# A change to a kernel

A Trainium2 kernel in Tile. Each change is traced through the code before it is run; then its result is given, and at the end why.

## The inputs

From the reference program:

~~~python
D_MODEL = 1024
BATCH = 1
SEQ = 128
DEPTH = 1
DEC_BATCH = 1
DEC_SEQ = 1024
PAST_LEN = 128
GRID_W = 64
N_DIR = 2
RWKV_HEADS = 8
RWKV_HEAD_DIM = 64
RWKV_WIDTH = RWKV_HEADS * RWKV_HEAD_DIM
DECAY_LORA = 64
ICLR_LORA = 64
GATE_LORA = 128
MLSTM_HEADS = 4
MLSTM_HEAD_DIM = 128
MLSTM_WIDTH = MLSTM_HEADS * MLSTM_HEAD_DIM
MLSTM_CHUNK = 64
D_FF = 2816
RMS_EPS = 1e-6
RWKV_GN_EPS = 64e-5
MLSTM_GN_EPS = 1e-5
DECAY_SCALE = 0.606531
RWKV_COLS = 3 * RWKV_WIDTH + N_DIR * DECAY_LORA + N_DIR * ICLR_LORA + GATE_LORA
MLSTM_COLS = 4 * MLSTM_WIDTH + 2 * N_DIR * MLSTM_HEADS
GATE_COLS = 2 * D_MODEL
IN_COLS = RWKV_COLS + MLSTM_COLS + GATE_COLS
kernel_name = 'bidir_rwkv7_mlstm_prefix_dit_step'
_first_inputs = setup_inputs
_narrow_inputs = setup_inputs
~~~

The reference program's inputs, by name, type and shape:

~~~text
x_prompt: float32 [1, 128, 1024]
x_sample: float32 [1, 1024, 1024]
c: float32 [1, 1024]
state_rwkv: float32 [1, 1, 2, 8, 64, 64]
state_mlstm_C: float32 [1, 1, 2, 4, 128, 128]
state_mlstm_n: float32 [1, 1, 2, 4, 128]
state_mlstm_m: float32 [1, 1, 2, 4]
c_ctx: float32 [1024]
ada_w: float32 [1, 1024, 6144]
ada_b: float32 [1, 6144]
norm_g: float32 [1, 4, 1024]
w_in: float32 [1, 1024, 6032]
rwkv_mu: float32 [1, 1920]
rwkv_w0: float32 [1, 2, 512]
rwkv_w_up: float32 [1, 2, 64, 512]
rwkv_a0: float32 [1, 2, 512]
rwkv_a_up: float32 [1, 2, 64, 512]
rwkv_g_up: float32 [1, 128, 512]
rwkv_kk_scale: float32 [1, 512]
rwkv_k_a: float32 [1, 512]
rwkv_r_k: float32 [1, 8, 64]
rwkv_lnx_g: float32 [1, 512]
rwkv_lnx_b: float32 [1, 512]
mlstm_conv: float32 [1, 3, 3, 1024]
mlstm_gate_b: float32 [1, 2, 2, 4]
mlstm_gn_g: float32 [1, 512]
w_branch_rwkv: float32 [1, 512, 1024]
w_branch_mlstm: float32 [1, 512, 1024]
w_out: float32 [1, 1024, 1024]
ffn_up: float32 [1, 1024, 5632]
ffn_conv: float32 [1, 3, 3, 2816]
ffn_conv_b: float32 [1, 2816]
ffn_down: float32 [1, 2816, 1024]
~~~

## The kernel

This version passes the check below. Parts that the changes do not touch are left out, as marked.

~~~python
from contextlib import ExitStack
import numpy as np
import concourse.bass as bass
import concourse.tile as tile
from concourse import mybir
F32 = mybir.dt.float32
F32R = mybir.dt.float32r
AF = mybir.ActivationFunctionType
ALU = mybir.AluOpType
PSUM = bass.MemoryType.PSUM
DRAM = bass.MemoryType.DRAM
T = 1152
NB = 9
G3 = 384
D = 1024
LC = 64
NCH = 18
DECAY = 0.606531
DFF = 2816
NFB = 22
BIG = 1.0e30
PARAM_ROWS = [
# ... lines 23 to 41 left out
def tile_kernel(tc, A, O, dbg=None, stop=None):
    with ExitStack() as ctx:
        _body(tc, ctx, A, O, dbg or {}, stop)
def _body(tc, ctx, A, O, dbg, stop):
# ... lines 46 to 51 left out
    dpool = ctx.enter_context(tc.tile_pool(name="dram", bufs=1, space=DRAM))
    def dram(name, shape):
        if name in dbg:
            return dbg[name]
        return dpool.tile(list(shape), F32, name=name)
    def pool(name, bufs, stack=None):
        return (stack or ctx).enter_context(tc.tile_pool(name=name, bufs=bufs))
# ... lines 59 to 62 left out
    def banks(**kw):
        pst[0].close()
        pst[0] = ExitStack()
        for nm, n in kw.items():
            rings[nm] = pst[0].enter_context(tc.tile_pool(name=nm, bufs=n, space=PSUM))
    def psg(shape, name="pg"):
        return rings["pg"].tile(shape, F32, tag="pg", name=name)
    def pss(shape, name="ps"):
        return rings["ps"].tile(shape, F32, tag="ps", name=name)
    def psf(shape, name="pf"):
        return rings["pf"].tile(shape, F32, tag="pf", name=name)
    ctx.callback(lambda: pst[0].close())
    banks(pg=3, ps=5)
    def xrows(b):
        return A["x_prompt"][0] if b == 0 else A["x_sample"][0][128 * (b - 1):128 * b]
# ... lines 78 to 97 left out
    wp = pool("wp", 2)
# ... lines 99 to 104 left out
    cr = crp.tile([128, 8, 2], F32, name="cr")
# ... lines 106 to 108 left out
    def load_x(b):
        xt = xp.tile([128, D], F32, name="xt", tag="xt", bufs=NB)
        dma(xt, xrows(b))
        xts.append(xt)
    ident = cst.tile([128, 128], F32, name="ident")
# ... lines 114 to 116 left out
    sel = cst.tile([128, 2], F32, name="sel")
# ... lines 118 to 121 left out
    eps6 = cst.tile([128, 1], F32, name="eps6")
    gp.memset(eps6, 1e-6)
    mhalf = cst.tile([128, 8], F32, name="mhalf")
    gp.memset(mhalf, -0.5)
    par = cst.tile([128, 512], F32, name="par")
    off = {}
    prow = pool("prow", 1, st0)
    def load_params(b0, b1, dma_, row):
# ... lines 130 to 132 left out
        for item in PARAM_ROWS:
# ... lines 134 to 137 left out
            ap = A[nm]
            ax = " ".join(f"a{i}" for i in range(len(ap.shape)))
            src = ap.rearrange(f"{ax} -> ({ax})").rearrange("(b p) -> b p", p=128)
            off[nm] = pos
# ... lines 142 to 154 left out
    load_params(0, 1, pdma, prow.tile([128, 128], F32, name="prow"))
    prow2 = prow.tile([128, 384], F32, name="prow2")
    def P(nm, i=0, n=1):
        return par[:, off[nm] + i:off[nm] + i + n]
    ones = cst.tile([128, 128], F32, name="ones")
    gp.memset(ones, 1.0)
    blk = cst.tile([128, 128], F32, name="blk")
# ... lines 162 to 164 left out
    msk = cst.tile([128, 2, 128], F32, name="msk")
# ... lines 166 to 174 left out
    AS = [actp.tile([128, 2, 8, G3], F32R, name=f"act{g}") for g in range(3)]
    modT = cst.tile([128, 48, 2], F32, name="modT")
    sc = cst.tile([128, 8, 32], F32, name="sc")
# ... lines 178 to 180 left out
    def mod_cols(c0, n, na, aw_, rowpool, ps_):
        rows = []
        for c in range(c0, c0 + n, 512):
# ... lines 184 to 192 left out
            row = rowpool.tile([128, m], F32, name="mrow", tag="mrow", bufs=1 if n == 384 else 2)
# ... lines 194 to 202 left out
    def ng(i):
        return P("norm_g", 8 * i, 8).unsqueeze(2).to_broadcast([128, 8, 2])
    def make_scale(name, blk0, i, plus):
        t_ = cst.tile([128, 8, 2], F32, name=name)
        v.scalar_tensor_tensor(t_, modT[:, blk0:blk0 + 8, :], plus, ng(i), op0=ALU.add, op1=ALU.mult)
        return t_
    sc1 = cst.tile([128, 8, 2], F32, name="sc1")
    sh1 = modT[:, 0:8, :]
    wa2 = A["ada_w"][0][:, 0:2 * D].rearrange("(p k) (a n) -> p k a n", k=8, a=2)
    def mods1(f):
        aw = awp.tile([128, 8, 2, 128], F32, name="aw")
        dma(aw, wa2[:, :, :, 128 * f:128 * f + 128])
        pm = pss([128, 256], "pmod")
        for k in range(8):
            j = 32 * (k % 4)
            pe.matmul(pm[j:j + 32], sc[:, k, :], aw[:, k].rearrange("p a n -> p (a n)"), start=(k < 4),
                      stop=(k >= 4), tile_position=(0, j))
        row = crp.tile([128, 256], F32, name="mrow", tag="mrow", bufs=3)
        s.activation(row, pm, AF.Copy)
        return row
    def mods1b(f, row):
        pt = pss([128, 2, 2], "pmt")
        for j in range(2):
            pe.matmul(pt[:, j, :], row[:, 128 * j:128 * j + 128], sel, start=True, stop=True)
        v.tensor_tensor(modT[:, f:f + 9:8, :], pt, par[:, off["ada_b"] + f:off["ada_b"] + f + 9:8].unsqueeze(2)
                        .to_broadcast([128, 2, 2]), op=ALU.add)
        v.scalar_tensor_tensor(sc1[:, f, :], modT[:, 8 + f, :], 1.0, P("norm_g", f).to_broadcast([128, 2]),
                               op0=ALU.add, op1=ALU.mult)
    def rstd_of(src, dst, eps, n):
        s.activation(dst, src, AF.Sqrt, bias=eps[:src.shape[0]], scale=1.0 / n)
        v.reciprocal(dst, dst)
    ssx = crp.tile([128, NB], F32, name="ssx")
    def norm_x(g):
        g3 = slice(3 * g, 3 * g + 3)
        for b in range(3 * g, 3 * g + 3):
            sq = xp.tile([128, D], F32, name="sq", tag="sq", bufs=2)
            if g == 1:
                v.scalar_tensor_tensor(sq, xts[b], 1.0, xts[b], op0=ALU.mult, op1=ALU.mult,
                                       accum_out=ssx[:, b:b + 1])
            else:
                s.activation(sq, xts[b], AF.Square, accum_out=ssx[:, b:b + 1])
        rstd_of(ssx[:, g3], ssx[:, g3], eps6, D)
        for b in range(3 * g, 3 * g + 3):
            v.tensor_scalar(xts[b], xts[b], ssx[:, b:b + 1], None, op0=ALU.mult)
    def mod_x(g, fs=range(8)):
        for f in fs:
# ... lines 249 to 252 left out
            hf = xp.tile([128, 3, 128], F32, name="hf0", tag="hf0", bufs=4)
# ... lines 254 to 268 left out
    def stage():
        return zst.tile([128, T], F32, name="zraw", tag="zraw")
    nsplit = [0]
    def split_w(srcs, nk, ncol, pool_=None, tag="w", bufs=2):
        raw = wp.tile([128, nk, ncol], F32, name="wraw", tag="wlo", bufs=4)
        n = nk // len(srcs)
        for i, src in enumerate(srcs):
            (dma if nsplit[0] < 3 else wdma)(raw[:, n * i:n * i + n], src)
        nsplit[0] += 1
        if pool_ is None:
            hi = wp.tile([128, nk, ncol], F32R, name="whi", tag="whi", bufs=2)
            lo = wp.tile([128, nk, ncol], F32R, name="wlo", tag="wlo", bufs=4)
        else:
            hi = pool_.tile([128, nk, ncol], F32R, name="whi", tag=tag + "hi", bufs=bufs)
            lo = pool_.tile([128, nk, ncol], F32R, name="wlo", tag=tag + "lo", bufs=bufs)
        s.activation(hi, raw, AF.Copy)
        v.tensor_tensor(lo, raw, hi.bitcast(F32), op=ALU.subtract)
        return hi, lo
    def kp(src):
        return src.rearrange("(k p) n -> p k n", p=128)
    PARTS = ((0, 0), (0, 1), (1, 0))
    def mm_split(out, wt, at, nk):
        i, last = 0, 3 * nk - 1
        for (hw, ha) in PARTS:
            for k in range(nk):
                pe.matmul(out, wt(hw, k), at(ha, k), start=(i == 0), stop=(i == last))
                i += 1
    def gemm_part(w2, g, evac, ncol=128, nk=8, ps_=None):
        pt = (ps_ or psg)([128, G3])
        mm_split(pt[:ncol], lambda h, k: w2[h][:, k, :], lambda h, k: AS[g][:, h, k, :], nk)
        evac(g, pt)
    def gemm_block(src, evac, nk=8, ncol=128, ps_=None):
        w2 = split_w([kp(src)], nk, ncol)
        for g in range(3):
            gemm_part(w2, g, evac, ncol, nk, ps_)
    w_in = A["w_in"][0]
    WL = cst.tile([128, 2, NCH, 4], F32, name="WL")
    hmu = cst.tile([128, 15], F32, name="hmu")
    omu = cst.tile([128, 15], F32, name="omu")
    v.tensor_scalar(hmu, P("rwkv_mu", 0, 15), 0.5, None, op0=ALU.mult)
    v.tensor_scalar(omu, P("rwkv_mu", 0, 15), -1.0, 1.0, op0=ALU.mult, op1=ALU.add)
    oka = cst.tile([128, 4], F32, name="oka")
    SEG = ((0, 128), (128, T))
    def zr_evac(i, raw, dst):
        def evac(g, pt):
            s.activation(raw[:, G3 * g:G3 * g + G3], pt, AF.Copy)
            s.activation(dst[:, G3 * g:G3 * g + G3], pt, AF.Identity, scale=omu[:, i:i + 1])
        return evac
    def zr_shift(i, raw, dst):
        for a, b in SEG:
            v.scalar_tensor_tensor(dst[:, a + 1:b], raw[:, a:b - 1], hmu[:, i:i + 1], dst[:, a + 1:b],
                                   op0=ALU.mult, op1=ALU.add)
            v.scalar_tensor_tensor(dst[:, a:b - 1], raw[:, a + 1:b], hmu[:, i:i + 1], dst[:, a:b - 1],
                                   op0=ALU.mult, op1=ALU.add)
    def zr_block(i, dst):
        raw = stage()
        gemm_block(w_in[:, 128 * i:128 * i + 128], zr_evac(i, raw, dst))
        zr_shift(i, raw, dst)
    rows = [mods1(0)]
    for b in range(3):
        load_x(b)
    rws = [xp.tile([128, T], F32, name=f"raw{i}") for i in (12, 13)]
    twd, zad = stage(), stage()
    first = [(split_w([kp(w_in[:, 128 * i:128 * i + 128])], 8, 128), zr_evac(i, raw, x))
             for i, raw, x in zip((12, 13), rws, (twd, zad))]
    rows.append(mods1(1))
    norm_x(0)
    pts = [psg([128, G3]) for _ in first]
    for f in range(9):
        if f == 4:
            norm_x(1)
        if f == 6:
            norm_x(2)
        if f < 8:
            mods1b(f, rows[f])
            mod_x(0, [f])
        if f < 6:
            rows.append(mods1(f + 2))
        if f == 0:
            for b in range(3, 6):
                load_x(b)
        if f == 2:
            for b in range(6, NB):
                load_x(b)
        if f == 0:
            continue
        for (w2, _), pt in zip(first, pts):
            for i, (hw, ha) in enumerate(PARTS):
                pe.matmul(pt, w2[hw][:, f - 1, :], AS[0][:, ha, f - 1, :], start=(f == 1 and i == 0),
                          stop=(f == 8 and i == 2))
    for (_, ev), pt in zip(first, pts):
        ev(0, pt)
    for g in range(1, 3):
        mod_x(g)
        for w2, ev in first:
            gemm_part(w2, g, ev)
    load_params(1, 4, pdma, prow2)
    for i, raw, x in zip((12, 13), rws, (twd, zad)):
        zr_shift(i, raw, x)
    st0.close()
    if "hT" in dbg:
        for g in range(3):
            for q in range(2):
                dma(dbg["hT"][q, :, :, G3 * g:G3 * g + G3], AS[g][:, q].bitcast(F32))
    if stop == "h":
        return
    stp = ExitStack()
    pp = pool("prep", 1, stp)
    tp = pool("prept", 2, stp)
    sp = pool("sol", 1, stp)
    qap = pool("qacc", 1, stp)
    rst = pp.tile([128, 6, LC], F32, name="rst")
    gp.memset(rst, 1.0)
    gp.memset(rst[:, :, 0:1], 0.0)
    def stack(x, name):
        xs = []
        for d in range(2):
            r, q = slice(64 * d, 64 * d + 64), slice(64 - 64 * d, 128 - 64 * d)
            xd = pp.tile([128, T], F32R, name=f"{name}{d}")
            s.activation(xd[r], x[r], AF.Copy)
            v.tensor_tensor(xd[q], x[r], xd[r].bitcast(F32), op=ALU.subtract)
            xs.append(xd)
        return xs
    v.tensor_scalar(oka, P("rwkv_k_a", 0, 4), -1.0, 1.0, op0=ALU.mult, op1=ALU.add)
    s.activation(twd, twd, AF.Tanh)
    twd = stack(twd, "twd")
    zad = stack(zad, "zad")
    sgd = stage()
    zr_block(14, sgd)
    s.activation(sgd, sgd, AF.Sigmoid)
    adma(sgdd, sgd)
    def solve(r, d, e, spare=None):
        NI = 96
        q = slice(NI * r, NI * r + NI)
        edma = pdma if e is gp else dma
        Lf = sp.tile([NI, 1024], F32, name="La", tag="L", bufs=3)
        Xf = sp.tile([NI, 1024], F32, name="Lb", tag="L", bufs=3) if spare is None else spare[:NI, :1024]
        edma(Lf, Ad[d, q])
        L = Lf.rearrange("n (j i) -> n j i", i=32)
        X = Xf.rearrange("n (i c) -> n i c", c=32)
        e.memset(Xf, 0.0)
        e.memset(Xf[:, 0:1024:33], 1.0)
        tmp = sp.tile([NI, 256], F32, name="tmp", tag="tmp", bufs=2)
        for j in range(31) if d == 0 else range(31, 0, -1):
            i, c = (slice(j + 1, 32), slice(0, j + 1)) if d == 0 else (slice(0, j), slice(j, 32))
            n, m = i.stop - i.start, c.stop - c.start
            t3 = tmp[:, 0:n * m].rearrange("q (i c) -> q i c", c=m)
            e.tensor_tensor(t3, L[:, j, i].unsqueeze(2).to_broadcast([NI, n, m]),
                            X[:, j:j + 1, c].to_broadcast([NI, n, m]), op=ALU.mult)
            e.tensor_tensor(X[:, i, c], X[:, i, c], t3, op=ALU.subtract)
        edma(Xnd[d, q], Xf)
        e.tensor_copy(Lf.rearrange("n (s t) -> n s t", t=32), X.rearrange("n t s -> n s t"))
        edma(Xtd[d, q], Lf)
    NZ0, NZ1 = 3, 3
    def zg(f, ps_=None):
        sg = stage()
        def evac(g, pt):
            s.activation(sg[:, G3 * g:G3 * g + G3], pt, AF.Tanh, scale=0.5)
        gemm_block(w_in[:, 3984 + 128 * f:4112 + 128 * f], evac, ps_=ps_)
        adma(sgz[f], sg)
    def zm_gates(_):
        gt = stage()
        gb = pp.tile([16, 1], F32, name="gb")
        dma(gb, A["mlstm_gate_b"].rearrange("l a d h -> (l a d h)").unsqueeze(1))
        def evac(g, pt):
            s.activation(gt[:16, G3 * g:G3 * g + G3], pt[:16], AF.Identity, bias=gb)
        gemm_block(w_in[:, 3968:3984], evac, ncol=16)
        adma(gtd, gt[:16])
    def zm_o(f):
        so = stage()
        def evac(g, pt):
            s.activation(so[:, G3 * g:G3 * g + G3], pt, AF.Sigmoid)
        gemm_block(w_in[:, 3456 + 128 * f:3584 + 128 * f], evac)
        adma(sod[:, :, f, :].rearrange("b p t -> p b t"), so.rearrange("p (b t) -> p b t", t=128))
    def zm_v(f):
        vf = stage()
        def evac(g, pt):
            s.activation(vf[:, G3 * g:G3 * g + G3], pt, AF.Copy)
        gemm_block(w_in[:, 2944 + 128 * f:3072 + 128 * f], evac)
        vs = stage()
        for q in range(3):
            pt = pss([128, 3, 128], "ptvm")
            for j in range(3):
                b = 3 * q + j
                pe.transpose(pt[:, j, :], vf[:, 128 * b:128 * b + 128], ident)
            s.activation(vs[:, G3 * q:G3 * q + G3], pt.rearrange("p a b -> p (a b)"), AF.Copy)
        adma(vmd[:, :, f, :].rearrange("b p t -> p b t"), vs.rearrange("p (b t) -> p b t", t=128))
    def zm_qk(f):
        raw = stage()
        acc = qap.tile([128, T], F32, name="qacc")
        def evac(g, pt):
            s.activation(raw[:, G3 * g:G3 * g + G3], pt, AF.Copy)
            s.activation(acc[:, G3 * g:G3 * g + G3], pt, AF.Copy, scale=P("mlstm_conv", 8 * 4 + f))
        gemm_block(w_in[:, 1920 + 128 * f:2048 + 128 * f], evac)
        conv_taps(v, raw, acc, lambda t: P("mlstm_conv", 8 * t + f))
        s.activation(acc, acc, AF.Silu)
        adma(qkd[:, :, f, :].rearrange("b p t -> p b t"), acc.rearrange("p (b t) -> p b t", t=128))
    FILL = [[(zm_o, 0), (zm_qk, 0), (zm_gates, 0), (zm_qk, 1)],
            [(zm_o, 1), (zm_qk, 2), (zm_v, 0), (zm_qk, 3)],
            [(zm_o, 2), (zm_qk, 4), (zm_v, 1), (zm_qk, 5)],
            [(zm_o, 3), (zm_qk, 6), (zm_v, 2), (zm_qk, 7), (zm_v, 3), (zg, 0), (zg, 1), (zg, 2)]]
    for p in range(4):
        pc = slice(128 * p, 128 * p + 128)
        wraw = stage()[:, 0:512]
        wup = [pp.tile([128, 4, 128], F32R, name=f"wup{i}", tag=f"wup{i}") for i in range(2)]
        for i, nm in enumerate(("rwkv_w_up", "rwkv_a_up")):
            for h in range(2):
                dma(wraw[64 * h:64 * h + 64, 256 * i:256 * i + 256].rearrange("r (d c) -> r d c", d=2),
                    A[nm][0][:, :, pc].rearrange("d r c -> r d c"))
        wraw = wraw.rearrange("p (a c) -> p a c", c=128)
        s.activation(wup[0], wraw, AF.Copy)
        v.tensor_tensor(wup[1], wraw, wup[0].bitcast(F32), op=ALU.subtract)
        kt = pp.tile([128, T], F32, name="kt", tag="kt")
        zr_block(4 + p, kt)
        rt = pp.tile([128, T], F32, name="rt", tag="rt")
        zr_block(p, rt)
        vt = pp.tile([128, T], F32, name="vt", tag="vt")
        zr_block(8 + p, vt)
        kk = pp.tile([128, T], F32, name="kk", tag="kk")
        sq = pp.tile([128, T], F32, name="sqk", tag="zmisc")
        s.activation(sq, kt, AF.Square, scale=P("rwkv_kk_scale", p))
        for g in range(3):
            gs = slice(G3 * g, G3 * g + G3)
            pt = pss([128, G3], "ptss")
            pe.matmul(pt, blk, sq[:, gs], start=True, stop=True)
            v.tensor_scalar(kk[:, gs], pt, 1e-24, None, op0=ALU.max)
        s.activation(kk, kk, AF.Ln)
        s.activation(kk, kk, AF.Exp, scale=-0.5)
        v.scalar_tensor_tensor(kk, kt, P("rwkv_kk_scale", p), kk, op0=ALU.mult, op1=ALU.mult)
        kds = pp.tile([128, T], F32, name="kds", tag="kds")
        rf = rst.rearrange("p c t -> p (c t)")
        for d in range(2):
            Am = pp.tile([128, NCH, LC], F32, name="Am", tag="zmisc")
            cs_ = pp.tile([128, T], F32, name="cs", tag="cs")
            at_ = pp.tile([128, T], F32, name="at", tag="at")
            for g in range(3):
                gs = slice(G3 * g, G3 * g + G3)
                pt = pss([128, G3], "ptw")
                for i in range(2):
                    pe.matmul(pt, wup[i][:, d], twd[d][:, gs], start=(i == 0), stop=(i == 1))
                s.activation(cs_[:, gs], pt, AF.Sigmoid, bias=P("rwkv_w0", 4 * d + p))
                pt = pss([128, G3], "pta")
                for i in range(2):
                    pe.matmul(pt, wup[i][:, 2 + d], zad[d][:, gs], start=(i == 0), stop=(i == 1))
                s.activation(at_[:, gs], pt, AF.Sigmoid, bias=P("rwkv_a0", 4 * d + p))
            for g in range(3):
                gs = slice(G3 * g, G3 * g + G3)
                cg = slice(6 * g, 6 * g + 6)
                csf = cs_[:, gs]
                if d == 0:
                    v.tensor_tensor_scan(csf, rf, csf, 0.0, ALU.mult, ALU.add)
                else:
                    v.tensor_tensor_scan(csf[:, ::-1], rf, csf[:, ::-1], 0.0, ALU.mult, ALU.add)
                cs, at, r3, kk3, k3, kd = (x[:, gs].rearrange("p (c t) -> p c t", t=LC)
                                           for x in (cs_, at_, rt, kk, kt, kds))
                KR = tp.tile([128, 6, 2, LC], F32, name="KR", tag="KR")
                BK = tp.tile([128, 6, 2, LC], F32, name="BK", tag="BK")
                s.activation(KR[:, :, 1, :], cs, AF.Exp, scale=-DECAY)
                s.activation(cs, cs, AF.Exp, scale=DECAY)
                e0 = LC - 1 if d == 0 else 0
                f0 = 0 if d == 0 else LC - 1
                v.tensor_copy(WL[:, d, cg, p:p + 1], KR[:, :, 1, e0:e0 + 1])
                v.tensor_copy(KR[:, :, 0, f0:f0 + 1], kk3[:, :, f0:f0 + 1])
                if d == 0:
                    v.tensor_tensor(KR[:, :, 0, 1:LC], kk3[:, :, 1:LC], KR[:, :, 1, 0:LC - 1], op=ALU.mult)
                else:
                    v.tensor_tensor(KR[:, :, 0, 0:LC - 1], kk3[:, :, 0:LC - 1], KR[:, :, 1, 1:LC], op=ALU.mult)
                v.tensor_tensor(KR[:, :, 1, :], KR[:, :, 1, :], r3, op=ALU.mult)
                kx = kd if d == 0 else BK[:, :, 1, :]
                v.tensor_scalar(kx, at, P("rwkv_k_a", p), oka[:, p:p + 1], op0=ALU.mult, op1=ALU.add)
                v.tensor_tensor(kx, kx, k3, op=ALU.mult)
                v.tensor_tensor(BK[:, :, 0, :], at, kk3, op=ALU.mult)
                v.tensor_tensor(BK[:, :, 0, :], BK[:, :, 0, :], cs, op=ALU.mult)
                if d == 1:
                    v.tensor_tensor(kd, kd, kx, op=ALU.add)
                v.tensor_tensor(BK[:, :, 1, :], kx, cs, op=ALU.mult)
                dma(KRd[d, cg, p].rearrange("c k n -> k c n"), KR.rearrange("p c x t -> p c (x t)"))
                dma(BKd[d, cg, p, 0:64].rearrange("c k n -> k c n"), BK[0:64].rearrange("p c x t -> p c (x t)"))
                for x in range(2):
                    dma(BKd[d, cg, p, 64:128, 64 * x:64 * x + 64].rearrange("c k n -> k c n"),
                        BK[64:128, :, 1 - x, :])
                pt = pss([128, 6, LC], "ptA")
                for c in range(6):
                    for h in range(2):
                        hr = slice(64 * h, 64 * h + 64)
                        pe.matmul(pt[hr, c, :], BK[hr, c, 0, :], KR[hr, c, 0, :], start=True, stop=True)
                s.activation(Am[:, cg, :], pt, AF.Copy)
            dst = Ad[d, 72 * p:72 * p + 72].rearrange("(c h b) (s t) -> c h b s t", c=NCH, h=2, b=2, s=32)
            for h in range(2):
                for b in range(2):
                    r0 = 64 * h + 32 * b
                    dma(dst[:, h, b].rearrange("c s t -> s c t"), Am[r0:r0 + 32, :, 32 * b:32 * b + 32])
            if p == 3 and d == 1:
                solve(2, d, v, pp.tile([128, T], F32, name="Lb", tag="kk"))
            elif p > 0:
                solve(p - 1, d, gp)
            if d == 0:
                fill = iter(FILL[p])
                fn, f = next(fill)
                fn(f)
        vst = pp.tile([128, NB, 128], F32, name="vst", tag="zmisc")
        for q in range(3):
            pt = pss([128, 3, 128], "ptv")
            for j in range(3):
# ... lines 573 to 587 left out
    if stop in ("prep", "sol"):
        return
    banks(pg=2, ps=3, pf=3)
    mpc = ExitStack()
    yhp = pool("yh", 1, mpc)
    ysum = yhp.tile([128, NCH, 4, 64], F32, name="ysum", tag="yh")
# ... lines 594 to 596 left out
    TTs = [[ysp.tile([128, 4, 2, LC], F32, name=f"TT{d}{i}") for i in range(2)] for d in range(2)]
    ABs = [ysp.tile([128, 4, 2, LC], F32, name=f"AB{i}") for i in range(3)]
# ... lines 599 to 607 left out
    def new_suv(d, c):
        suv = cp.tile([128, 2, 2, 4, LC], F32, name="suv", tag=f"suv{d}", bufs=2)
        for h in range(2):
            r = slice(64, 128) if h == 0 else slice(0, 64)
            src = Vd[h, c * LC:c * LC + LC].rearrange("t p n -> t (p n)")
            dma(suv[r, h].rearrange("t x p n -> t x (p n)"), src.unsqueeze(1).to_broadcast([64, 2, 4 * LC]))
        return suv
    def init_state(d, latent, suv):
# ... lines 616 to 619 left out
        st = cp.tile([128, 4, 64], F32, name="st0", tag="sn")
# ... lines 621 to 629 left out
    def front(d, c):
        KA = cp.tile([128, 4, 2, 128], F32, name="KA", tag="KA", bufs=3)
# ... lines 632 to 634 left out
        BK = cp.tile([128, 4, 128], F32, name="BKs", tag="BKs", bufs=3)
        dma(BK, BKd[d, c].rearrange("p k n -> k p n"))
        TT = TTs[d][c % 2]
        XN = cp.tile([128, 4, 32], F32, name="XN", tag="XN", bufs=3)
# ... lines 639 to 652 left out
        AB = ABs[nstep[0] % 3]
        A0 = cp.tile([128, 4, 32], F32, name="A0", tag="A0")
# ... lines 655 to 667 left out
        BT = cp.tile([128, 4, 128], F32, name="BT", tag="BT")
        s.activation(BT, pt, AF.Copy)
        pt = psf([128, 4, 32], "pmh")
        HT = cp.tile([128, 4, 32], F32, name="HT", tag="HT")
# ... lines 672 to 689 left out
    def back(d, c, fr, suv, suv_next):
        KA, AB, BT, TT = fr
# ... lines 692 to 696 left out
        Pm = cp.tile([128, 4, LC], F32, name="Pm", tag="Pm")
# ... lines 698 to 705 left out
        py = pss([128, 4, LC], "pY")
# ... lines 707 to 721 left out
        sn = cp.tile([128, 4, LC], F32, name="sn", tag="sn")
# ... lines 723 to 729 left out
    def finish_ctx(d, sn):
        pt = pss([128, 4, 64], "pfs")
        for p in range(4):
            for h in range(2):
                hr = slice(64 * h, 64 * h + 64)
                pe.matmul(pt[hr, p, :], sn[hr, p, :], ident[hr, hr], start=True, stop=True)
        so = cp.tile([128, 4, 64], F32, name="so", tag="sn")
        v.tensor_copy(so, pt)
        dma(O["s_rwkv"][0, 0, d].rearrange("(p h) i j -> (h i) p j", h=2), so)
    gup = rp.tile([128, 512], F32, name="gup", bufs=1)
    dma(gup, A["rwkv_g_up"][0])
    def rpost(b):
        bs = slice(128 * b, 128 * b + 128)
        y = ysum[:, 2 * b:2 * b + 2].rearrange("t c p n -> t (c p) n")
        sgd = rp.tile([128, 128], F32, name="sgd2", tag="sgd2", bufs=2)
        dma(sgd, sgdd[:, bs])
        bon = rp.tile([128, 4, 128], F32, name="bon", tag="bon")
        dma(bon, bond[:, :, bs].rearrange("p c t -> c p t"))
        mu = rp.tile([128, 8], F32, name="ymu", tag="ymu", bufs=2)
        v.tensor_reduce(mu, y, axis=mybir.AxisListType.X, op=ALU.add)
        v.tensor_scalar(mu, mu, -1.0 / 64, None, op0=ALU.mult)
        sq = rp.tile([128, 64], F32, name="sqy", tag="sqy")
        va = rp.tile([128, 8], F32, name="yva", tag="yva", bufs=2)
# ... lines 753 to 765 left out
        yt = rp.tile([128, 4, 128], F32, name="yt", tag="yt")
# ... lines 767 to 775 left out
    for latent, order in ((False, [0, 1]), (True, list(range(2, NCH)))):
        for i in range(len(order)):
            for d in range(2):
                o = order if d == 0 else order[::-1]
                steps.append((d, o[i], latent, i == 0, o[i + 1] if i + 1 < len(o) else None))
    AHEAD = 2
    POST = {10: 0, 28: 4, 30: 5, 32: 3, 34: 6, 35: 2}
# ... lines 783 to 785 left out
    for n, (d, c, latent, first, cn) in enumerate(steps):
        while nf < min(n + AHEAD, len(steps)):
            fr[nf] = front(*steps[nf][:2])
            nf += 1
# ... lines 790 to 805 left out
    mbig = mg.tile([128, 2, 128], F32, name="mbig")
# ... lines 807 to 813 left out
    gT = [mg.tile([128, 128], F32, name=f"gT{i}") for i in range(3)]
    decb = mg.tile([128, 72], F32, name="decb")
    gi = mg.tile([128, 128], F32, name="gi")
    gf = mg.tile([128, 128], F32, name="gf")
# ... lines 818 to 822 left out
    lf = mg.tile([128, 128], F32, name="lf")
# ... lines 824 to 827 left out
    bb = mg.tile([128, 128], F32, name="bb")
    gg = mg.tile([128, 128], F32, name="gg")
    GG = mg.tile([128, 128], F32, name="GG")
    zz = mg.tile([128, 128], F32, name="zz")
    gp.memset(zz, 0.0)
    bG = mg.tile([128, 2], F32, name="bG")
    for d in range(2):
# ... lines 835 to 843 left out
        rr = mg.tile([4, NB, 2], F32, name=f"rr{d}")
        dma(rr, red[d].rearrange("(h c) x -> h c x", c=NB))
        mm = mg.tile([4, NB + 2], F32, name=f"mm{d}")
        m0 = mg.tile([4, 1], F32, name=f"m0{d}")
        dma(m0, A["state_mlstm_m"][0, 0, d].unsqueeze(1))
        mpv = mg.tile([4, NB], F32, name=f"mpv{d}")
# ... lines 850 to 861 left out
    mc = mg.tile([128, 1], F32, name="mc")
# ... lines 863 to 865 left out
    mx = mg.tile([128, 1], F32, name="mx")
    v.tensor_tensor(mx, mc, bG[:, 1:2], op=ALU.max)
    Ms = mg.tile([128, 128], F32, name="Ms")
    v.tensor_scalar(Ms, GG, mc, None, op0=ALU.max)
    em = mg.tile([128, 128], F32, name="em")
    v.tensor_tensor(em, bb, Ms, op=ALU.add)
    s.activation(em, em, AF.Exp, scale=-1.0)
    it = mg.tile([128, 128], F32, name="it")
    s.activation(it, Ms, AF.Exp, scale=-1.0, bias=mc)
    wj = mg.tile([128, 128], F32, name="wj")
    v.tensor_scalar(wj, gg, mx, None, op0=ALU.subtract)
    s.activation(wj, wj, AF.Exp)
    dc = mg.tile([128, 1], F32, name="dc")
    v.tensor_tensor(dc, mc, mx, op=ALU.subtract)
    s.activation(dc, dc, AF.Exp)
    for d in range(2):
        r = slice(64 * d, 64 * d + 36)
        dma(Mrd[0, d], Ms[r])
        dma(Mrd[1, d], it[r])
        dma(dcd[d].unsqueeze(1), dc[r])
    for t_, o in zip((gg, em, wj), gT):
        pt = pss([128, 128], "pgt")
        pe.transpose(pt, t_, ident)
        v.tensor_copy(o, pt)
    dma(decb, dcd.rearrange("d r -> (d r)").unsqueeze(0).to_broadcast([128, 72]))
    if stop == "yr":
        mpc.close()
        return
    SCL = 128.0 ** -0.5
    with tc.tile_pool(name="ms", bufs=2) as mp:
        hsum = yhp.tile([128, NB, 4, 128], F32, name="hsum", tag="yh")
        seen = set()
        def cidx(d, c):
            return 64 * d + c
        def cols(t_, d, c):
            return t_[:, 64 * d:64 * d + 36].rearrange("p (h c) -> p h c", c=NB)[:, :, c]
        def mchunk(d, c, CN):
            qk = mp.tile([128, 8, 128], F32, name="qk", tag="qk")
            dma(qk, qkd[c])
            vx = mp.tile([128, 4, 130], F32, name="vx", tag="vx")
            dma(vx[:, :, 0:128], vmd[c])
            gp.memset(vx[:, :, 128:129], 1.0)
            MI = mp.tile([128, 2, 4, 128], F32, name="MI", tag="MI")
            for x in range(2):
                src = Mrd[x, d].rearrange("(h c) t -> h c t", c=NB)[:, c, :]
                dma(MI[:, x], src.unsqueeze(0).to_broadcast([128, 4, 128]))
            dm = mp.tile([128, 4, 128], F32, name="dm", tag="dm")
            for h in range(4):
                v.scalar_tensor_tensor(dm[:, h, :], MI[:, 0, h, :], cols(gT[0], d, c)[:, h:h + 1], mbig[:, d, :],
                                       op0=ALU.subtract, op1=ALU.max)
            s.activation(dm, dm, AF.Exp, scale=-1.0)
            v.scalar_tensor_tensor(MI[:, 1], qk[:, 0:4, :], SCL, MI[:, 1], op0=ALU.mult, op1=ALU.mult)
            pp_ = psf([128, 4, 128], "pmP")
            for h in range(4):
                pe.matmul(pp_[:, h, :], qk[:, 4 + h, :], qk[:, h, :], start=True, stop=True)
            v.scalar_tensor_tensor(dm, pp_, SCL, dm, op0=ALU.mult, op1=ALU.mult)
            pk = psf([128, 4, 128], "pmk")
            for h in range(4):
                pe.transpose(pk[:, h, :], qk[:, 4 + h, :], ident)
            kw = mp.tile([128, 4, 128], F32, name="kw", tag="kw")
            for h in range(4):
                s.activation(kw[:, h, :], pk[:, h, :], AF.Copy, scale=cols(gT[2], d, c)[:, h:h + 1])
            CN2 = mp.tile([128, 4, 130], F32, name="CN", tag=f"CN{d}")
            gp.tensor_tensor(CN2[:, :, 0:129], CN[:, :, 0:129],
                             decb[:, 36 * d:36 * d + 36].rearrange("p (h c) -> p h c", c=NB)[:, :, c]
                             .unsqueeze(2).to_broadcast([128, 4, 129]), op=ALU.mult)
            for q in range(2):
                pn = pss([128, 2, 130], "pmN")
                for j in range(2):
                    h = 2 * q + j
                    pe.matmul(pn[:, j, 0:129], dm[:, h, :], vx[:, h, 0:129], start=True, stop=False)
                    pe.matmul(pn[:, j, 0:129], MI[:, 1, h, :], CN[:, h, 0:129], start=False, stop=True)
                den = mp.tile([128, 2], F32, name="den", tag="den")
                v.tensor_tensor(den, pn[:, :, 128], cols(gT[1], d, c)[:, 2 * q:2 * q + 2], op=ALU.max)
                v.scalar_tensor_tensor(den, pn[:, :, 128], -1.0, den, op0=ALU.mult, op1=ALU.max)
                v.reciprocal(den, den)
                hs = hsum[:, c, 2 * q:2 * q + 2, :]
                rb = den.unsqueeze(2).to_broadcast([128, 2, 128])
                if c not in seen:
                    for j in range(2):
                        s.activation(hs[:, j, :], pn[:, j, 0:128], AF.Copy, scale=den[:, j:j + 1])
                else:
                    ht = mp.tile([128, 2, 128], F32, name="ht", tag="ht")
                    v.tensor_tensor(ht, pn[:, :, 0:128], rb, op=ALU.mult)
                    gp.tensor_tensor(hs, hs, ht, op=ALU.add)
                pc = pss([128, 2, 130], "pmC")
                for j in range(2):
                    h = 2 * q + j
                    pe.matmul(pc[:, j, 0:129], kw[:, h, :], vx[:, h, 0:129], start=True, stop=True)
                v.tensor_tensor(CN2[:, 2 * q:2 * q + 2, 0:129], pc[:, :, 0:129], CN2[:, 2 * q:2 * q + 2, 0:129],
                                op=ALU.add)
            seen.add(c)
            return CN2
        def mfinish(c):
            h3 = hsum[:, c]
            mu = mf.tile([128, 4], F32, name="mu", tag="mu")
            v.tensor_reduce(mu, h3, axis=mybir.AxisListType.X, op=ALU.add)
            v.tensor_scalar(mu, mu, -1.0 / 128, None, op0=ALU.mult)
            sq = mf.tile([128, 4, 128], F32, name="sqm", tag="sqm")
            va = mf.tile([128, 4], F32, name="va", tag="va")
            for h in range(4):
                s.activation(sq[:, h, :], h3[:, h, :], AF.Square, bias=mu[:, h:h + 1], accum_out=va[:, h:h + 1])
            v.tensor_scalar(va, va, 1.0 / 128, 1e-5, op0=ALU.mult, op1=ALU.add)
            gp.tensor_tensor(va, va, mhalf[:, 0:4], op=ALU.pow)
            for h in range(4):
                v.tensor_scalar(h3[:, h, :], h3[:, h, :], mu[:, h:h + 1], va[:, h:h + 1], op0=ALU.add, op1=ALU.mult)
            so = mf.tile([128, 4, 128], F32, name="som", tag="sqm")
            dma(so, sod[c])
            pt = psf([128, 4, 128], "pmf")
            for h in range(4):
                pe.transpose(pt[:, h, :], h3[:, h, :], ident)
            for h in range(4):
                v.scalar_tensor_tensor(so[:, h, :], pt[:, h, :], P("mlstm_gn_g", h), so[:, h, :],
                                       op0=ALU.mult, op1=ALU.mult)
            dma(ymd[:, :, 128 * c:128 * c + 128].rearrange("h p t -> p h t"), so)
        fin, F1 = [], 1
        for latent in (False, True):
            CNs = []
            for d in range(2):
                CN = mp.tile([128, 4, 130], F32, name="CN", tag=f"CN{d}")
                if not latent:
                    gp.memset(CN, 0.0)
                else:
                    cn = mf.tile([128, 4, 128], F32, name="cn0", tag="sqm")
                    dma(cn, A["state_mlstm_C"][0, 0, d].rearrange("h v k -> v h k"))
                    nr = mf.tile([4, 128], F32, name="nr0", tag="nr0")
                    dma(nr, A["state_mlstm_n"][0, 0, d])
                    pt = pss([128, 4, 128], "pmi")
                    for h in range(4):
                        pe.transpose(pt[:, h, :], cn[:, h, :], ident)
                    v.tensor_copy(CN[:, :, 0:128], pt)
                    pt = pss([128, 4], "pmi2")
                    pe.transpose(pt, nr, ident[0:4, 0:4])
                    v.tensor_copy(CN[:, :, 128], pt)
                CNs.append(CN)
            for i in range(8 if latent else 1):
                for d in range(2):
                    c = 0 if not latent else (1 + i if d == 0 else 8 - i)
                    done = c in seen
                    CNs[d] = mchunk(d, c, CNs[d])
                    if done:
                        fin.append(c)
                    if len(fin) > F1:
                        mfinish(fin.pop(0))
            if not latent:
                for d in range(2):
                    pt = pss([128, 4, 128], "pmo")
                    for h in range(4):
                        pe.transpose(pt[:, h, :], CNs[d][:, h, 0:128], ident)
                    co = mf.tile([128, 4, 128], F32, name="co", tag="sqm")
                    v.tensor_copy(co, pt)
                    dma(O["s_C"][0, 0, d].rearrange("h v k -> v h k"), co)
                    pt = pss([4, 128], "pmo2")
                    pe.transpose(pt, CNs[d][:, :, 128], ident)
                    no = mf.tile([4, 128], F32, name="no", tag="nr0")
                    v.tensor_copy(no, pt)
                    dma(O["s_n"][0, 0, d], no)
        while fin:
            mfinish(fin.pop(0))
    if stop == "ym":
        mpc.close()
        return
    for f in range(NZ0, 16 - NZ1):
        zg(f)
    mpc.close()
    with tc.tile_pool(name="br", bufs=1) as bp, tc.tile_pool(name="brl", bufs=2) as bl:
        ys = [bp.tile([128, 2, 4, T], F32R, name="y2" + nm) for nm in "mr"][::-1]
        def load_y(y2, src, dma_):
            for k in range(4):
                yt = stage()
                dma_(yt, src[k])
                s.activation(y2[:, 0, k], yt, AF.Copy)
                v.tensor_tensor(y2[:, 1, k], yt, y2[:, 0, k].bitcast(F32), op=ALU.subtract)
        load_y(ys[0], yrd, pdma)
        for f in range(16 - NZ1, 16):
            zg(f, pss)
        load_y(ys[1], ymd, dma)
        banks(pg=5, ps=3)
        wb = (A["w_branch_rwkv"][0], A["w_branch_mlstm"][0])
        for f in range(8):
            w2 = split_w([kp(w[:, 128 * f:128 * f + 128]) for w in wb], 8, 128)
            mod_cols(128 * (16 + 3 * f), 384, 128,
                     lambda: stage()[:, 0:D].rearrange("p (k n) -> p k n", k=8), bl, pss)
            sgs = []
            for i in range(2):
                t_ = bl.tile([128, T], F32, name=f"sg{i}", tag="sg", bufs=3)
                dma(t_, sgz[8 * i + f])
                sgs.append(t_)
            for g in range(3):
                gs = slice(G3 * g, G3 * g + G3)
                for i in range(2):
                    pt = psg([128, G3], "pbr")
                    mm_split(pt, lambda h, k: w2[h][:, 4 * i + k, :], lambda h, k: ys[i][:, h, k, gs], 4)
                    v.scalar_tensor_tensor(sgs[i][:, gs], sgs[i][:, gs], 1.0, pt, op0=ALU.add, op1=ALU.mult)
                m = sgs[0][:, gs]
                gp.tensor_tensor(m, m, sgs[1][:, gs], op=ALU.add)
                s.activation(AS[g][:, 0, f, :], m, AF.Copy, scale=0.5)
                v.scalar_tensor_tensor(AS[g][:, 1, f, :], m, 0.5, AS[g][:, 0, f, :].bitcast(F32),
                                       op0=ALU.mult, op1=ALU.subtract)
    zsc.close()
    sc2 = make_scale("sc2", 32, 2, 1.0)
    g1 = make_scale("g1", 16, 1, 0.0)
    sh2 = modT[:, 24:32, :]
    if stop == "merged":
        for g in range(3):
            for q in range(2):
                dma(dbg["mT"][q, :, :, G3 * g:G3 * g + G3], AS[g][:, q].bitcast(F32))
        return
    def modulate(pool, xh, b, scale, shift, AS):
        g, o = divmod(b, 3)
        c = 0 if b == 0 else 1
        for q in range(2):
            pt = pss([128, 4, 128], "ptx")
            for j in range(4):
                f = 4 * q + j
                pe.transpose(pt[:, j, :], xh[:, 128 * f:128 * f + 128], ident)
            hf = pool.tile([128, 4, 128], F32, name="hf", tag="hf")
            for j in range(4):
                f = 4 * q + j
                if b == NB - 1 and j % 2:
                    s.activation(hf[:, j, :], pt[:, j, :], AF.Identity, scale=scale[:, f, c:c + 1],
                                 bias=shift[:, f, c:c + 1])
                else:
                    v.tensor_scalar(hf[:, j, :], pt[:, j, :], scale[:, f, c:c + 1], shift[:, f, c:c + 1],
                                    op0=ALU.mult, op1=ALU.add)
            hi = AS[g][:, 0, 4 * q:4 * q + 4, 128 * o:128 * o + 128]
            lo = AS[g][:, 1, 4 * q:4 * q + 4, 128 * o:128 * o + 128]
            s.activation(hi, hf, AF.Copy)
            (v if b == NB - 1 else gp).tensor_tensor(lo, hf, hi.bitcast(F32), op=ALU.subtract)
    def bcast_rows(row, pool, src):
        rows = []
        for c in range(2):
            dst = row(c)
            dg = pool.tile([128, 2, 4, 128], F32, name="dg", tag="wlo", bufs=4)
            for q in range(2):
                pt = psg([128, 4, 128], "pbc")
                v.tensor_tensor(dg[:, q], ident.unsqueeze(1).to_broadcast([128, 4, 128]),
                                src[:, 4 * q:4 * q + 4, c:c + 1].to_broadcast([128, 4, 128]), op=ALU.mult)
                pe.matmul(pt, ones, dg[:, q], start=True, stop=True)
                v.tensor_copy(dst[:, 512 * q:512 * q + 512], pt.rearrange("p a b -> p (a b)"))
            rows.append(dst)
        return rows
    with tc.tile_pool(name="wo", bufs=1) as wop, tc.tile_pool(name="wot", bufs=2) as wt:
        gr = None
        wo2 = [split_w([A["w_out"][0][128 * k:128 * k + 128].unsqueeze(1)], 1, D, wop, f"wo{k}", 1) for k in range(8)]
        def wo_mm(pts, blocks):
            for k in range(8):
                for b in blocks:
                    g, o = divmod(b, 3)
                    for q in range(2):
                        for i, (ha, hw) in enumerate(((0, 0), (0, 1), (1, 0))):
                            pe.matmul(pts[b][q], AS[g][:, ha, k, 128 * o:128 * o + 128],
                                      wo2[k][hw][:, 0, 512 * q:512 * q + 512], start=(k == 0 and i == 0),
                                      stop=(k == 7 and i == 2))
        for blocks in ((0, 1),) + tuple((b,) for b in range(2, NB)):
            pts = {b: [psg([128, 512], "pwo") for q in range(2)] for b in blocks}
            wo_mm(pts, blocks)
            if gr is None:
                gr = bcast_rows(lambda c: wop.tile([128, D], F32, name=f"grow{c}"), wp, g1)
            for b in blocks:
                c = 0 if b == 0 else 1
                ob = wt.tile([128, D], F32, name="ob", tag="wox")
                xt = wt.tile([128, D], F32, name="xt2", tag="xt2")
                dma(xt, xrows(b))
                ss = wt.tile([128, 2], F32, name="sso", tag="sso")
                for q in range(2):
                    pt = pts[b][q]
                    s.activation(ob[:, 512 * q:512 * q + 512], pt, AF.Square, accum_out=ss[:, q:q + 1])
                    v.tensor_tensor(ob[:, 512 * q:512 * q + 512], pt, gr[c][:, 512 * q:512 * q + 512], op=ALU.mult)
                rs = wt.tile([128, 1], F32, name="rso", tag="rso")
                v.tensor_tensor(rs, ss[:, 0:1], ss[:, 1:2], op=ALU.add)
                rstd_of(rs, rs, eps6, D)
                v.scalar_tensor_tensor(xt, ob, rs, xt, op0=ALU.mult, op1=ALU.add)
                dma(x1d[b], xt)
                s2 = wt.tile([128, 1], F32, name="s2o", tag="s2o")
                s.activation(ob, xt, AF.Square, accum_out=s2)
                rstd_of(s2, s2, eps6, D)
                v.tensor_scalar(ob, xt, s2, None, op0=ALU.mult)
                modulate(wt, ob, b, sc2, sh2, AS)
    if "h2T" in dbg:
        for g in range(3):
# ... lines 1147 to 1151 left out
    NG = 2
    with tc.tile_pool(name="fa", bufs=1) as fa:
        acc = fa.tile([128, NB, D], F32, name="facc")
        with tc.tile_pool(name="ff", bufs=NG + 1) as fp, tc.tile_pool(name="fc", bufs=1) as fc, \
                tc.tile_pool(name="wd", bufs=NG + 1) as wdp:
            uas = {}
            def up_act(i):
                raw = fc.tile([128, T], F32, name="uraw", tag="uraw")
                ua = fc.tile([128, T], F32, name="ua", tag="ua")
                def evac(g, pt):
                    gs = slice(G3 * g, G3 * g + G3)
                    s.activation(raw[:, gs], pt, AF.Copy)
                    s.activation(ua[:, gs], pt, AF.Identity, scale=P("ffn_conv", 22 * 4 + i),
                                 bias=P("ffn_conv_b", i))
                gemm_block(up[:, 128 * i:128 * i + 128], evac)
                conv_taps(v, raw, ua, lambda t: P("ffn_conv", 22 * t + i))
                s.activation(ua, ua, AF.Silu)
                uas[i] = ua
            def up_val(i):
                ua = uas.pop(i)
                f2 = fp.tile([128, 2, T], F32R, name="f2", tag="f2")
                def evac(g, pt):
                    gs = slice(G3 * g, G3 * g + G3)
                    v.tensor_tensor(ua[:, gs], pt, ua[:, gs], op=ALU.mult)
                    s.activation(f2[:, 0, gs], ua[:, gs], AF.Copy)
                    v.tensor_tensor(f2[:, 1, gs], ua[:, gs], f2[:, 0, gs].bitcast(F32), op=ALU.subtract)
                gemm_block(up[:, DFF + 128 * i:DFF + 128 * i + 128], evac)
                return f2
            def out_norm(b):
                sq = fc.tile([128, D], F32, name="sq3", tag="uraw")
                ss = fa.tile([128, 2], F32, name="ss3", tag="ss3", bufs=3)
                for q in range(2):
                    qs = slice(512 * q, 512 * q + 512)
                    s.activation(sq[:, qs], acc[:, b, qs], AF.Square, accum_out=ss[:, q:q + 1])
                v.tensor_scalar(ss[:, 0:1], ss[:, 0:1], 1.0 / D, 1e-6, op0=ALU.mult, op1=ALU.add)
                s.activation(ss[:, 1:2], ss[:, 1:2], AF.Sqrt, bias=ss[:, 0:1], scale=1.0 / D)
                v.reciprocal(ss[:, 1:2], ss[:, 1:2])
                return ss[:, 1:2]
            def out_sum(b, rs):
                x, y = x3[b // 3][:, b % 3, :], x3[b // 3][:, 3 + b % 3, :]
                out = O["y_prompt"][0] if b == 0 else O["y_sample"][0][128 * (b - 1):128 * b]
                for q in range(2):
                    qs = slice(512 * q, 512 * q + 512)
                    v.scalar_tensor_tensor(x[:, qs], y[:, qs], rs, x[:, qs], op0=ALU.mult, op1=ALU.add)
                    if b == NB - 1:
                        dma(out[:, qs], x[:, qs])
                if b < NB - 1:
                    dma(out, x)
            aw_ = lambda: wp.tile([128, 8, 128], F32, name="aw", tag="wlo", bufs=4)
            up_act(0)
            for g0 in range(0, NFB, NG):
# ... lines 1203 to 1213 left out
                if last:
                    gr = bcast_rows(lambda c: wp.tile([128, D], F32, name="grow", tag="whi", bufs=2), wp, g2)
                    rs = []
                    x3 = [actp.tile([128, 6, D], F32, name="x3", tag=f"act{g}") for g in range(3)]
# ... lines 1218 to 1238 left out
_INS = ['x_prompt', 'x_sample', 'c', 'state_rwkv', 'state_mlstm_C', 'state_mlstm_n', 'state_mlstm_m', 'c_ctx',
# ... lines 1240 to 1243 left out
_OUTS = [("y_prompt", (1, 128, 1024)), ("y_sample", (1, 1024, 1024)), ("s_rwkv", (1, 1, 2, 8, 64, 64)),
         ("s_C", (1, 1, 2, 4, 128, 128)), ("s_n", (1, 1, 2, 4, 128)), ("s_m", (1, 1, 2, 4))]
def kernel(**inputs):
# ... lines 1247 to 1250 left out
    for name in _INS:
        a = np.ascontiguousarray(inputs[name])
        arrays[f"in_{name}"] = a
        A[name] = nc.dram_tensor(f"in_{name}", a.shape, mybir.dt.from_np(a.dtype), kind="ExternalInput").ap()
    O = {n: nc.dram_tensor(n, sh, F32, kind="ExternalOutput").ap() for n, sh in _OUTS}
# ... lines 1256 to 1260 left out
~~~

## The check

Each version is built for the chip and then run in the instruction-level simulator with its race detector on. The run must end, and the outputs must be finite and agree with the reference within bounds. A version can fail by a data race, a semaphore race, a deadlock, NaN or inf, wrong values, a read of memory that it has not written, or a refusal by the build. The simulator fills memory that was never written with NaN and refuses most reads of bytes that still belong to an earlier tile. Tile gives a tile its slot at its first write; tiles of one tag take their slots in the order in which the code first writes them, while other ready work may be reordered; a deadlock over slots is found when the kernel is built.

## Change 1, to the kernel above

~~~diff
--- before.py
+++ after.py
@@ -419,7 +419,7 @@
         edma(Xnd[d, q], Xf)
         e.tensor_copy(Lf.rearrange("n (s t) -> n s t", t=32), X.rearrange("n t s -> n s t"))
         edma(Xtd[d, q], Lf)
-    NZ0, NZ1 = 3, 3
+    NZ0, NZ1 = 4, 3
     def zg(f, ps_=None):
         sg = stage()
         def evac(g, pt):
@@ -466,7 +466,8 @@
     FILL = [[(zm_o, 0), (zm_qk, 0), (zm_gates, 0), (zm_qk, 1)],
             [(zm_o, 1), (zm_qk, 2), (zm_v, 0), (zm_qk, 3)],
             [(zm_o, 2), (zm_qk, 4), (zm_v, 1), (zm_qk, 5)],
-            [(zm_o, 3), (zm_qk, 6), (zm_v, 2), (zm_qk, 7), (zm_v, 3), (zg, 0), (zg, 1), (zg, 2)]]
+            [(zm_o, 3), (zm_qk, 6), (zm_v, 2), (zm_qk, 7), (zm_v, 3), (zg, 0), (zg, 1), (zg, 2),
+             (zg, 3)]]
     for p in range(4):
         pc = slice(128 * p, 128 * p + 128)
         wraw = stage()[:, 0:512]
@@ -978,7 +979,7 @@
                 v.scalar_tensor_tensor(so[:, h, :], pt[:, h, :], P("mlstm_gn_g", h), so[:, h, :],
                                        op0=ALU.mult, op1=ALU.mult)
             dma(ymd[:, :, 128 * c:128 * c + 128].rearrange("h p t -> p h t"), so)
-        fin, F1 = [], 1
+        fin, late = [], 1
         for latent in (False, True):
             CNs = []
             for d in range(2):
@@ -1005,7 +1006,7 @@
                     CNs[d] = mchunk(d, c, CNs[d])
                     if done:
                         fin.append(c)
-                    if len(fin) > F1:
+                    if len(fin) > late:
                         mfinish(fin.pop(0))
             if not latent:
                 for d in range(2):
@@ -1040,7 +1041,7 @@
         for f in range(16 - NZ1, 16):
             zg(f, pss)
         load_y(ys[1], ymd, dma)
-        banks(pg=5, ps=3)
+        banks(pg=4, ps=4)
         wb = (A["w_branch_rwkv"][0], A["w_branch_mlstm"][0])
         for f in range(8):
             w2 = split_w([kp(w[:, 128 * f:128 * f + 128]) for w in wb], 8, 128)
~~~

### Trace

1. The hunks in order.
 - `NZ0, NZ1 = 3, 3` becomes `4, 3`: it moves the lower bound of `range(NZ0, 16 - NZ1)` from 3 to 4.
 - `FILL[3]` gains `(zg, 3)`: one more gate block in the p = 3 filler list. It touches the `zraw` stage ring, the `wlo`/`whi` tags, the `pg` ring and DRAM `sgz[3]`.
 - `F1` becomes `late` at its definition and at its one printed use, value 1 in both.
 - `banks(pg=5, ps=3)` becomes `banks(pg=4, ps=4)`: PSUM rings for the branch phase and everything after it.

2. Coverage of `sgz`. The branch loop reads `sgz[8 * i + f]` for i in 0..1 and f in 0..7, so indices 0..15. Writers before: 0,1,2 from FILL, 3..12 from the middle loop, 13,14,15 from `range(16 - NZ1, 16)`. Writers after: FILL gives 0..3, `range(4, 13)` gives 4..12, the last loop gives 13..15. Each index is written exactly once, and all writes precede the reads in program order.

3. Is `(zg, 3)` actually consumed? `fill = iter(FILL[p])` is created at d == 0, with one `next(fill)` there. The code that drains the rest lies in the omitted lines 573 to 587. If it drained a fixed count, the ninth item could be lost. FILL[0] to FILL[2] hold 4 entries and FILL[3] holds 8 in the passing code, and `zg` 0, 1, 2 sit at positions 6 to 8 of the last list. Those have no other printed writer, so the omitted code runs a variable-length list to its end in some form. A cap of exactly eight is not shown; the deciding line is left out and is not guessed at.

4. The `zg(3)` call itself. The weight slice is `w_in[:, 3984 + 384 : 4112 + 384]`, 128 columns. `ps_=None` selects `psg`, here the `pg=3` ring, the same as `zg(2)`. Its `stage()` takes the next `zraw` slot; the tile is written by `evac` for g = 0, 1, 2 (columns 0..1151) and then read by `adma(sgz[f], sg)`. No tile is held beyond the call, so no slot cycle appears. AS still holds the normalised input: it is rewritten only at `s.activation(AS[g][:, 0, f, :], ...)` in the branch loop.

5. Does any name captured by `F1` remain? The printed uses are `fin, late = [], 1` and `if len(fin) > late`. Is `late` shadowing something? Omitted lines 1203 to 1213 use `last`, a different name, and nothing printed reads `late` elsewhere. Value and behaviour are the same: with one chunk pending, a second append pops the first.

6. PSUM capacity: 4 + 4 = 8 banks, equal to the 8 banks of 2 KiB per partition that the Trainium skill's PSUM page gives. Each tile is at most [128, 512] fp32, one bank.

7. Does any phase need five live `pg` tiles? Branch loop: `pt = psg([128, G3], "pbr")` lives for one product and its evacuation, so four suffice. `zg(f, pss)` runs before the rebank. `mod_cols` receives `pss`, whose ring grows from 3 to 4.

8. The output projection. For `blocks = (0, 1)`, `pts` calls psg 2 × 2 = 4 times. `wo_mm` writes all four tiles before any is evacuated; k is the outer loop, so all four stay open until k = 7. Then, before the evacuation, `gr is None` is true and `bcast_rows(..., g1)` calls `psg([128, 4, 128], "pbc")`. That is a fifth `pg` tile while pts[0][0], pts[0][1], pts[1][0], pts[1][1] are live.

9. Can the fifth wait for a release? Slots come at first write, so "pbc" needs one of the four. The earliest release is pts[0][0], whose last reader is `v.tensor_tensor(ob[...], pt, gr[c][:, ...])`. It reads `gr[0]`, the row written by `v.tensor_copy(dst[...], pt...)` from the first "pbc". So "pbc" waits for pts[0][0] to be read out, and that read waits for "pbc". Could reordering put "pbc" first? Tiles of one tag are first written in code order, and every pts tile is first written in `wo_mm`, ahead of `pe.matmul(pt, ones, dg[:, q], ...)`. The cycle is closed. With pg=5, the fifth slot served the "pbc" tiles in turn.

10. Is there an intervening `banks` call? Between `banks(pg=4, ps=4)` and the projection, the printed lines run through `zsc.close()`, `make_scale`, `modulate` and `bcast_rows` unbroken, with no rebank. `psg` uses tag "pg" for both names, so the two share the ring.

11. The `ps` side: `modulate` draws "ptx" one at a time, so four banks do no harm. The FFN part is partly left out and comes after the cycle.

12. Ranking: the moved `zg` block and the rename close on printed lines, bar the unseen drain of FILL. The `pg` ring one slot short in the first projection trip is certain on every schedule and is found over slots as the kernel is built. The forecast is a deadlock between "pbc" and the evacuation of pts[0][0].

Verdict before the run: it deadlocks (chance of passing: 3 in 100).

### Result

The version deadlocked.

~~~text
DeadlockException: Deadlock detected!
Tile xt2_14583 (needed by I-14584, InstDMACopy from kernel.py::1130) is waiting for a slot of tag 'xt2' (without tag= or offset=, a tile's tag is its name) of pool 'wot' (bufs=2); all of that tag's slots are held by xt2_14447, xt2_14490.
Tile pbc_14428 (needed by I-14430, InstMatmult from kernel.py::1105) is waiting for a slot of tag 'pg' of pool 'pg' (bufs=4); all of that tag's slots are held by pwo_14326, pwo_14327, pwo_14328, pwo_14329.
Tile wlo_15302 (needed by I-15304, InstTensorTensor from kernel.py::285) is waiting for a slot of tag 'wlo' (without tag= or offset=, a tile's tag is its name) of pool 'wp' (bufs=4); all of that tag's slots are held by dg_14427, dg_14437, wlo_15203, wraw_15299.
If the tiles on a line above must be live at the same time, raise bufs= for their tag or give some of them another tag.
  line 1257, in kernel: with tile.TileContext(nc) as tc:
~~~

## Trying a fix

Steps 8 and 9 found it: pbc_14428 is the fifth `pg` tile, and pwo_14326 to pwo_14329 hold `bufs=4`. The `xt2` and `wlo` lines are waits behind it. The projection's rows need a slot outside `pg`; `ps` has four, so the new split stays.

~~~diff
--- before.py
+++ after.py
@@ -1094,5 +1094,5 @@
             s.activation(hi, hf, AF.Copy)
             (v if b == NB - 1 else gp).tensor_tensor(lo, hf, hi.bitcast(F32), op=ALU.subtract)
-    def bcast_rows(row, pool, src):
+    def bcast_rows(row, pool, src, ps_=None):
         rows = []
         for c in range(2):
@@ -1100,5 +1100,5 @@
             dg = pool.tile([128, 2, 4, 128], F32, name="dg", tag="wlo", bufs=4)
             for q in range(2):
-                pt = psg([128, 4, 128], "pbc")
+                pt = (ps_ or psg)([128, 4, 128], "pbc")
                 v.tensor_tensor(dg[:, q], ident.unsqueeze(1).to_broadcast([128, 4, 128]),
                                 src[:, 4 * q:4 * q + 4, c:c + 1].to_broadcast([128, 4, 128]), op=ALU.mult)
@@ -1123,5 +1123,5 @@
             wo_mm(pts, blocks)
             if gr is None:
-                gr = bcast_rows(lambda c: wop.tile([128, D], F32, name=f"grow{c}"), wp, g1)
+                gr = bcast_rows(lambda c: wop.tile([128, D], F32, name=f"grow{c}"), wp, g1, pss)
             for b in blocks:
                 c = 0 if b == 0 else 1
~~~

The four "pbc" tiles take `ps` slots, each freed by its own `v.tensor_copy`, and "ptx" follows them in code order, so `gr` no longer waits for a "pwo" release. The total stays at eight banks. The FFN call keeps `psg`, whatever its left-out lines do with the rings. The remaining risk is a left-out FFN line that also needs a fifth `pg` tile, hidden so far by this deadlock; it looks small. Chance of passing: 89 in 100.

The patched version passed the check.

The pass confirms that the cycle is gone and that the unseen FFN lines run with the rings as they stand; the patched version was not run on a chip. The patch cures the fault: the projection's row broadcasts no longer draw on the ring that the projection fills. All of change 1 stays, and no order beyond need is added; these broadcasts now share `ps` with "ptx", and the FFN call of `bcast_rows` still draws on `pg`. The try's word "need" is too strong: by the slot rule, a call of `bcast_rows` before `wo_mm` would also break the cycle with four `pg` slots. No other printed place needs mending.

## Why change 1 failed

The deciding rule comes from Tile's first-write slot rule and the code's order: a ring needs a slot for every tile that must be written before its first release can come. Here that is 4 + 1 = 5, unless the broadcast draws on another ring or comes before the projection's tiles. Before the change, `banks(pg=5, ps=3)` protected these lines with exactly that spare slot.

On a chip. The build stops while the instructions are being ordered, so no program exists and nothing reaches a chip.

The trace in hindsight. Steps 8 and 9 decided it.

Step 4 is false where it says that AS "is rewritten only at `s.activation(AS[g][:, 0, f, :], ...)`". The lo half is also rewritten by `v.scalar_tensor_tensor(AS[g][:, 1, f, :], ...)`, and `modulate` rewrites both halves later. All of these follow `(zg, 3)`, so that step's conclusion stands.

Step 3 left the draining of `fill` to omitted lines. The patched version keeps `NZ0 = 4` and the ninth entry, and no other printed call writes `sgz[3]`, so its pass settles that the entry runs. It also settles the rename in step 5, and the check found no second fault in the FFN part that step 11 set aside.

To carry over. When a change takes slots from a Tile ring, as a move of PSUM banks does, count the tiles of the shrunken tag that must be live at once in every phase that uses the ring, one-time first-trip work included. A tile that can wait for a release which does not depend on it needs no slot of its own.
